# A change to a kernel

A Trainium2 kernel in raw Bass. Each change is traced through the code before it is run; then its result is given, and at the end why.

## The inputs

From the reference program:

~~~python
D_MODEL = 1024
BATCH = 1
SEQ = 256
DEPTH = 2
GRID_W = 64
CTX_LEN = 256
HEAD_DIM = 64
MIX_HEADS = D_MODEL // HEAD_DIM
A_Q_HEADS = MIX_HEADS // 2
A_KV_HEADS = A_Q_HEADS // 4
B_Q_HEADS = MIX_HEADS - A_Q_HEADS
B_KV_HEADS = B_Q_HEADS // 4
WINDOW = 128
BLOCK = 128
NA_ROWS = 8
NA_COLS = 16
NA_QCOLS = 16
NA_KCOLS = NA_QCOLS + NA_COLS
C_HEADS = D_MODEL // (2 * HEAD_DIM)
C_V_DIM = 2 * HEAD_DIM
D_FF = 4 * D_MODEL
ROPE_THETA = 10000.0
EPS = 1e-6
A_QW = A_Q_HEADS * HEAD_DIM
A_KVW = A_KV_HEADS * HEAD_DIM
B_QW = B_Q_HEADS * HEAD_DIM
B_KVW = B_KV_HEADS * HEAD_DIM
EVEN_WIDTHS = (A_QW, A_KVW, A_KVW, B_QW, B_KVW, B_KVW)
EVEN_IN = A_QW + 2 * A_KVW + B_QW + 2 * B_KVW
EVEN_OUT = A_QW + B_QW
C_QKW = C_HEADS * 2 * HEAD_DIM
C_VW = C_HEADS * C_V_DIM
ODD_IN = 2 * C_QKW + C_VW
MLA_HEADS = D_MODEL // 2 // HEAD_DIM
MLA_NOPE = 64
MLA_ROPE = 32
MLA_QK = MLA_NOPE + MLA_ROPE
MLA_V = HEAD_DIM
Q_LORA = 3 * D_MODEL // 8
KV_LORA = D_MODEL // 4
Q_BLOCK = 128
def setup_inputs(seed=0):
    out = dict(first_inputs(seed))
    for name, value in second_inputs(seed + 1).items():
        if name != "x":
            out[name + "_2"] = value
    return out
def setup_inputs(seed=0):
    import zlib
    import numpy as np
    out = dict(_drawn_inputs(seed))
    spreads = {}
    factors = {'norm1_g': 3.989,
     'a_sink': 8.0,
     'b_rpb': 8.0,
     'lam_q1': 8.0,
     'subln_g': 3.911,
     'attn_norm_2': 4.921,
     'g_cq_2': 8.0,
     'g_ckv_2': 8.0,
     'g_mla_q_2': 8.0,
     'g_mla_k_2': 8.0,
     'g_dil_q_2': 8.0,
     'g_dil_k_2': 8.0,
     'ffn_norm_2': 2.846,
     'conv_b_2': 5.841}
    for name, (base, spread) in spreads.items():
        noise = np.random.default_rng([zlib.crc32(name.encode()), seed]).standard_normal(out[name].shape)
        drawn = base * np.exp(spread * noise) if base else spread * noise
        out[name] = jnp.asarray(drawn.astype(out[name].dtype))
    for name, factor in factors.items():
        out[name] = (out[name] * factor).astype(out[name].dtype)
    return out
~~~

## The kernel

This version passes the check below. Parts that the changes do not touch are left out, as marked.

~~~python
from contextlib import ExitStack
import math
import numpy as np
import concourse.bass as bass
from concourse import mybir
F32 = mybir.dt.float32
F32R = mybir.dt.float32r
I32 = mybir.dt.int32
ALU = mybir.AluOpType
ACT = mybir.ActivationFunctionType
AX_X = mybir.AxisListType.X
P = 128
D = 1024
KT = D // P
# ... lines 15 to 17 left out
PW = 256
BANKS = 7
ROW_BANK = 7
RAW = 6
SPLIT = 4
# ... lines 23 to 32 left out
FF_PAIRS = FF_T // 2
# ... lines 34 to 41 left out
ROWS = {}
# ... lines 43 to 47 left out
ROWS_W = _at
CONST = {}
_at = 0
for _name, _w in (("ident", P), ("cos", TB * HD), ("sin", TB * HD), ("window", 384), ("near", 64), ("inv_freq", 16),
                  ("flip", P)):
    CONST[_name] = _at
    _at += _w
CONST_W = _at
GROUPS = 4
# ... lines 57 to 63 stand in the diff
    c[:, 0:128] = np.eye(P, dtype=f)
    inv = (np.float64(10000.0) ** (-np.arange(16) / 16)).astype(f)
    t = np.arange(N)
    ar = (t // GRID_W).astype(f)[:, None] * inv
    ac = (t % GRID_W).astype(f)[:, None] * inv
    ang = np.concatenate([ar, ar, ac, ac], 1)
    sign = np.tile(np.repeat(np.array([-1, 1], f), 16), 2)
    for b in range(TB):
        rows = slice(b * P, (b + 1) * P)
# ... lines 73 to 91 left out
class Chunk:
    def __init__(self, n, name, layer, k0, kts, c0, cols, kt_lo, col_lo, direct):
        self.n, self.name, self.layer, self.k0, self.kts, self.c0, self.cols = n, name, layer, k0, kts, c0, cols
        self.kt_lo, self.col_lo = kt_lo, col_lo
        self.direct = direct
        self.users = []
        self.s = self.pool = self.low = None
class Unit:
    def __init__(self, kind, key, layer=0, panel=None, n=0, t=None, tb=0, i=0, g=0, c=0, up=0, ft=None, what=None,
                 job=None, map=0, wide=False, rope=False, src=None, dst=None, kts=0, width=0, name=None, gain=None,
                 shift=None, scale=None, gate=None, group=None, four=None, st=None):
        self.kind, self.key, self.layer, self.panel = kind, key, layer, panel
# ... lines 104 to 106 left out
        self.shift, self.scale, self.gate, self.group = shift, scale, gate, group
        self.st = st
        self.four = four
        self.u = None
        self.chunks, self.splits = [], []
def plan():
    units, panels, index = [], [], {}
    def add(kind, key=None, **fields):
        x = Unit(kind, key, **fields)
        units.append(x)
        if key is not None:
            index[key] = x
        return x
# ... lines 120 to 127 stand in the diff
                if n is not None:
                    yield dict(kind="ada_row", layer=layer, n=n, i=i, four=members,
                               pan=("ada_w", layer, 0, KT, n * PW))
                if g and i == 0:
                    yield dict(kind="ada", layer=layer, n=groups[g - 1][0], four=groups[g - 1])
    def put(d):
        d = dict(d)
        pan = d.pop("pan", None)
        if pan is not None:
            d["panel"] = panel(*pan)
        x = add(d.pop("kind"), d.pop("key", None), **d)
# ... lines 139 to 148 stand in the diff
        for d in () if name == "n1" and layer == 0 else between:
            put(d)
        if dst == "AT" and not (name == "n1" and layer == 0):
            add("apply", layer=layer, i=0, kts=kts, st=index[("stat", name, layer)])
    def factored(name, layer, gain, width=N):
        return Unit("stat", ("stat", name, layer), name=name, layer=layer, width=width, gain=gain, src="H", dst="RAW",
                    kts=KT)
    def prepare(st, n):
        add("prep", ("prep", st.name, st.layer, n), layer=st.layer, n=n, st=st)
    def statistic(st):
        units.append(st)
        index[st.key] = st
    def attention(jobs, fill=()):
        fill = list(fill)
        put_in = 0
        fours = four_count
        size = 1 if jobs[0].get("maps", 1) == 2 else 2
        steps = [jobs[i:i + size] for i in range(0, len(jobs), size)]
        n = len(steps)
        for i in range(n + (3 if size == 2 else 4)):
            for j in steps[i - 2] if size == 1 and 0 <= i - 2 < n else ():
                add("mix", ("mix", j["j"]), job=j)
            for j in steps[i] if i < n else ():
                for m in range(j.get("maps", 1)):
                    add("score", ("score", j["j"], m), map=m, job=j)
            for j in steps[i - 2] if 0 <= i - 2 < n else ():
                if j["keys"] == 512:
                    add("turn_p", ("turn_p", j["j"]), job=j, four=[j])
                elif j is steps[i - 2][0]:
                    x = add("turn_p", ("turn_p", j["j"]), job=j, four=steps[i - 2])
                    index[("turn_p", steps[i - 2][1]["j"])] = x
            for j in steps[i] if i < n else ():
                for m in range(j.get("maps", 1)):
                    add("soft", job=j, st=index[("score", j["j"], m)])
            if size == 1 and 0 <= i - 3 < n:
                add("value", ("value", jobs[i - 3]["j"]), job=jobs[i - 3])
            if size == 2 and i % 2 == 0 and 0 <= i - 4 < n:
                four = steps[i - 4] + steps[i - 3]
                x = add("value", ("value", four[0]["j"]), job=four[0], four=four, c=fours[0])
                fours[0] += 1
                for j in four:
                    j["of"] = x
            while put_in < len(fill) and put_in * n < (i + 1) * len(fill):
                put(fill[put_in])
                put_in += 1
        if size == 2:
            add("flush", ("flush", jobs[0]["layer"]), layer=jobs[0]["layer"])
# ... lines 196 to 201 left out
    def mlp(layer, wide, later=(), first=None, after=None):
        def hidden_units(g, ns):
            for n in ns:
                pan = first if first is not None and g + n == 0 else panel("mlp_w1", layer, 0, KT, g * D + n * PW)
                for t in ((0, 1) if wide else (None,)):
                    add("relu2", ("relu2", layer, g, n, t), layer=layer, g=g, n=n, t=t, panel=pan, wide=wide)
        ahead = 0 if wide else 1
        hidden_units(0, range(4))
        for d in later:
            put(d)
        for g in range(4):
            if g < 3:
                hidden_units(g + 1, range(ahead))
            for n in range(4):
                pan = panel("mlp_w2", layer, g * D, KT, n * PW)
                for t in (0, 1):
                    add("resid", ("resid", "mlp", layer, n, t), layer=layer, n=n, g=g, t=t, panel=pan, wide=wide,
                        src="HID", gate=5, kts=KT, group=("relu2", layer, g))
                if after is not None and g == 3 and n:
                    prepare(after, n - 1)
            if g < 3:
                hidden_units(g + 1, range(ahead, 4))
    def project_out(name, layer, gate, wide, after=None):
        for n in range(4):
            pan = panel(name, layer, 0, KT, n * PW)
            for t in (0, 1):
                add("resid", ("resid", name, layer, n, t), layer=layer, n=n, t=t, panel=pan, wide=wide,
                    src="OT", gate=gate, kts=KT, group=None)
            if after is not None and n:
                prepare(after, n - 1)
    def row(n):
        add("ada_row", layer=0, n=n, i=0, four=[n], panel=panel("ada_w", 0, 0, KT, n * PW))
    def sums(*ns):
        for n in ns:
            put(dict(kind="ada", layer=0, n=n, four=[n]))
# ... lines 237 to 240 left out
    st = units[-1]
# ... lines 242 to 245 left out
    first = panel("even_w_in", 0, 0, KT, 0)
# ... lines 247 to 255 left out
    add("ahead", i=0, panel=first)
# ... lines 257 to 262 left out
    for n in range(6):
# ... lines 264 to 266 left out
        pan = panel("even_w_in", 0, 0, KT, n * PW) if n else first
        add("tok", ("tok", 0, n, 0), layer=0, n=n, tb=0, panel=pan, rope=n < 3)
        add("tok", ("tok", 0, n, 2), layer=0, n=n, tb=2, panel=pan, rope=False)
    for ft in (0, 1, 2, 3, 8, 9, 4, 5, 6, 7, 10, 11):
        add("turn", ("turn", 0, ft), layer=0, ft=ft)
    jobs = []
    for kind in "AB":
        for h in range(0, 8, 2):
            for b in range(TB):
# ... lines 276 to 290 stand in the diff
            pan = panel("odd_w_in", 0, 0, KT, n * PW) if n else first
            add("tok", ("tok", 1, n, 0), layer=1, n=n, tb=0, panel=pan, rope=part < 2)
            if part:
                add("tok", ("tok", 1, n, 2), layer=1, n=n, tb=2, panel=pan, rope=False)
        for d in turns:
            put(d)
        turns = []
    for i in range(4):
        add("turn", ("turn", 1, "q", i), layer=1, ft=("q", i))
# ... lines 300 to 312 stand in the diff
        add("rstd", ("rstd", "attn", l), layer=l, st=st)
        for n in range(3):
            pan = panel("w_in_2", l, 0, KT, n * PW, PW if n < 2 else 160)
            add("latent", ("latent", l, n), layer=l, n=n, panel=pan)
        add("turn_r", ("turn_r", l), layer=l, st=st)
        if l == 0:
            add("final", ("final",), st=st)
        def dil(n):
            add("dil", ("dil", l, n), layer=l, n=n, panel=panel("w_in_2", l, 0, KT, 672 + n * PW))
        def turns(what):
# ... lines 323 to 328 left out
        def mkv(n):
            add("mkv", ("mkv", l, n), layer=l, n=n, panel=panel("w_ukv_2", l, 0, KVT, n * PW))
# ... lines 331 to 335 left out
        for n in range(3):
            add("mq", ("mq", l, n), layer=l, n=n, panel=panel("w_uq_2", l, 0, QLT, n * PW))
# ... lines 338 to 348 left out
        turns("dq")
        dil(3)
        post("dk")
        turns("mq")
        dil(4)
        tail("dk")
        turns("mk")
        dil(5)
        turns("dk")
        attention([job(kind=k, layer=2 + l, h=h + i, b=b, keys=256) for k in "MN" for h in range(0, 8, 2)
# ... lines 359 to 362 left out
        def ffn_up(g, pairs):
            for i in pairs:
                n = 4 * g + i
                for up in (0, 1):
                    pan = panel("w_up_2", l, 0, KT, (up * FF_PAIRS + n) * PW)
                    add("conv", ("conv", l, g, i, up), layer=l, n=n, i=i, g=g, up=up, panel=pan, c=l * FF_PAIRS + n)
        after = factored("attn", 1, "attn_norm") if l == 0 else None
        ffn_up(0, range(4))
        for g, pairs in enumerate(groups):
            if g + 1 < len(groups):
                ffn_up(g + 1, range(1))
            for n in range(4):
                pan = panel("w_down_2", l, g * D, 2 * pairs, n * PW)
                for t in (0, 1):
                    add("resid", ("resid", "ffn", l, n, t), layer=l, n=n, g=g, t=t, panel=pan, wide=False, src="HID",
                        gate=None, kts=2 * pairs, group=("conv", l, g))
                if after is not None and g == len(groups) - 1 and n:
                    prepare(after, n - 1)
            if g + 1 < len(groups):
                ffn_up(g + 1, range(1, groups[g + 1]))
        st = after
    u = 0
    count = dict(mod=0, square=0, scaled=0, hid=0, rot=0, rope=0, post=0, conv=0, comb=0, sumsq=0, mid=0, rstd=0, nm=0,
                 statn=0, sums=0, relu=0, ada_row=0, ada=0, ada_group=0)
    chunks, of_panel = [], []
    for name, layer, k0, kts, c0, cols in panels:
        mine = []
        direct = name in ("ada_w", "w_uq_2", "w_ukv_2")
        if name in ("w_uq_2", "w_ukv_2"):
            parts = [(0, kts, 0, cols)]
        elif name in ("ada_w", "even_w_in", "odd_w_in") or (name == "w_in_2" and c0 >= 2 * PW):
# ... lines 394 to 396 left out
        for kt_lo, kn, col_lo, cn in parts:
            chunks.append(Chunk(len(chunks), name, layer, k0 + kt_lo * P, kn, c0 + col_lo, cn, kt_lo, col_lo, direct))
            mine.append(chunks[-1])
        of_panel.append(mine)
    for pos, x in enumerate(units):
        if x.kind not in ("ada_row", "ahead", "post", "tail", "apply", "mix", "soft", "flush", "prep", "rstd", "final", "near"):
            x.u = u
            u += 1
        if x.panel is not None:
            x.chunks = of_panel[x.panel]
            if x.wide or x.kind == "resid":
                x.chunks = x.chunks[x.t:x.t + 1]
            for c in x.chunks:
                c.users.append(pos)
        if x.kind == "ada_row":
# ... lines 412 to 414 left out
        if x.kind in ("ada_row", "ada"):
# ... lines 416 to 427 left out
        if x.kind == "relu2" or (x.kind == "conv" and x.up):
            x.hid = count["hid"]
            count["hid"] += 1
            if x.kind == "relu2":
                x.relu = count["relu"]
                count["relu"] += 1
        elif x.kind == "tok" and x.rope:
# ... lines 435 to 442 left out
        if x.kind == "conv":
            x.conv = count["conv"]
            count["conv"] += 1
# ... lines 446 to 448 left out
    split = [c for c in chunks if not c.direct]
    tails = {("even_w_out", 0): ("value", jobs[-8]["j"]), ("even_w_out", 1): ("flush", 0),
             ("even_w_out", 2): ("resid", "even_w_out", 0, 0, 0), ("even_w_out", 3): ("resid", "even_w_out", 0, 0, 1),
             ("odd_w_out", 0): ("mix", last_heads[-2]["j"]), ("odd_w_out", 1): ("mix", last_heads[-1]["j"]),
             ("odd_w_out", 2): ("turn_o", 1, 2), ("odd_w_out", 3): ("turn_o", 1, 3)}
    at, lows = -1, [0, 0]
    for i, c in enumerate(split):
        c.s = i
        if i >= SPLIT:
            at = max(at, split[i - SPLIT].users[-1])
        before = [d for d in chunks[:max(0, c.n - RAW + 1)] if d.direct]
        loaded = before[-1].users[-1] if before else -1
# ... lines 461 to 467 stand in the diff
            at = max(at, units.index(index[tails[c.name, c.c0 // P]]))
        put_at = at
        after = units[at + 1]
        if after.kind == "stat" and after.dst == "AT" and at >= 0:
            if after.width == 2 * N or units[at].splits:
                put_at += 1
        else:
            while put_at + 2 < c.users[0] and units[put_at + 1].kind in ("stat", "apply", "prep"):
                put_at += 1
        at = put_at
        assert at < c.users[0]
# ... lines 479 to 481 left out
        if at < 0:
            at = 0
        units[at].splits.append(c)
    return units, chunks, index
def two_block_kernel(nc, A, out_h):
    units, chunks, index = plan()
# ... lines 488 to 490 left out
    with ctx:
# ... lines 492 to 504 left out
        HID = sb("HID", [P, 2, KT, 2 * N], F32R)
        rest_of_tok = sb("rest_of_tok", [P, 10240 - 2 * KT * 2 * N])
        PR = sb("PR", [P, 4, 512])
# ... lines 508 to 517 left out
        MOD = sb("MOD", [P, 2, 48, 2])
        GS = sb("GS", [P, 2, KT, 2])
        CS = sb("CS", [P, KT, GW + 2 * GROUPS - 2])
        ADR = sb("ADR", [P, 2, PW])
        ADS = sb("ADS", [P, GROUPS, 2, 2])
# ... lines 523 to 561 left out
        bank_filled = sem("bank_filled")
# ... lines 563 to 616 left out
        vstep = sem("vstep")
# ... lines 618 to 622 left out
        def consumed(eng, u):
            eng.wait_ge(bank_drained[u % BANKS], u // BANKS + 1)
# ... lines 625 to 664 left out
        def norm_dst(x, kt, lo, hi):
            if x.dst == "AT":
                return WORK[:, kt, lo:hi]
            if x.dst == "H":
                return H[:, kt, lo:hi]
            return CQ[:, kt + (QLT if x.dst == "CKV" else 0), lo:hi]
# ... lines 671 to 677 left out
        split_chunks = [c for c in chunks if not c.direct]
        turn_os = [x for x in units if x.kind == "turn_o"]
        fours = [x for x in units if x.kind == "value" and x.four]
# ... lines 681 to 683 left out
        ada_turns = [x for x in units if x.kind == "ada"]
        relus = [x for x in units if x.kind == "relu2"]
# ... lines 686 to 696 left out
        conv_hid = [index[("conv", x.layer, x.key[2], x.i, 1)].hid for x in units if x.kind == "conv"]
        diff_jobs = [x.job for x in units if x.kind == "value" and x.job["kind"] == "D"]
        total = 0
        for x in stats_by_n:
            if x.dst == "AT":
                x.scaled_at = []
                for kt in range(KT):
                    x.scaled_at.append(total)
                    total += 1 if x.shift is not None and x.width == 2 * N and kt % 2 else x.width // N
# ... lines 706 to 732 left out
        def score_waits(x):
# ... lines 734 to 743 left out
            return [index[("turn", j["layer"]) + key].u for key in keys]
# ... lines 745 to 754 left out
        def value_waits(j):
            h, kind, l = j["h"], j["kind"], j["layer"]
            if kind == "D":
                return [index[("tok", 1, 8 + h // 2, tb)].u for tb in (0, 2)]
# ... lines 759 to 762 left out
            return [index[("tok", 0, 5 if kind[-1] == "B" else 2, tb)].u for tb in (0, 2)]
# ... lines 764 to 768 left out
        def turned_to(x):
# ... lines 770 to 773 left out
            if x.ft[0][0] == "m":
                at = (8 if x.ft[0] == "mk" else 0) + 2 * x.ft[1]
                return QT[0:QK, :].rearrange("p (k a t) -> p k a t", a=2, t=N)[:, at:at + 2, 1, :]
# ... lines 777 to 783 left out
        def turn_pairs(x, b):
# ... lines 785 to 797 left out
            for c in range(2):
                for tb in range(TB):
                    lo = c * N + tb * P
                    if what[0] == "m":
                        src = (MQ if what == "mq" else MK)[:, tb, 2 * i + c, :]
                        out.append((b[0:QK, lo:lo + P], src))
                    else:
                        c0 = (512 if what == "dk" else 0) + (2 * i + c) * P
                        out.append((b[:, lo:lo + P], DQKV[:, tb, c0:c0 + P]))
            return out
        def turn_waits(pe, x):
            if x.layer == 0:
                n = x.ft // 2 if x.ft < 4 else 3 + (x.ft - 4) // 2 if x.ft < 8 else 2 if x.ft < 10 else 5
                of = [index[("tok", 0, n, 0)], index[("tok", 0, n, 2)]]
            elif x.layer == 1:
                what, i = x.ft
                of = [index[("tok", 1, i, 0)]] if what == "q" else [index[("tok", 1, 4 + i // 2, tb)] for tb in (0, 2)]
            else:
                pe.wait_ge(post_done, index[("post", x.layer - 2, x.ft[0])].post + 1)
                of = []
            for y in of:
                if y.rope:
                    pe.wait_ge(rope_done, y.rot + 1)
                else:
                    consumed(pe, y.u)
# ... lines 823 to 825 left out
        def turned_four(x):
            j = x.job
            slot = (PT0 if j["layer"] == 0 else PT2)[:, j["of"].c % 2, :].rearrange("p (t q) -> p t q", q=N)
            at = 4 * (j["h"] % 2) if len(x.four) == 1 else 0
            return slot[:, at:at + 4, j["b"] * P:j["b"] * P + P]
# ... lines 831 to 837 left out
        def four_to(x, part):
            kind = x.job["kind"]
            ft = x.job["h"] // 2 + (4 if kind[-1] in "BN" else 0)
            lo = N if kind[0] == "C" else 0
            return AT[:, part, ft, lo:lo + N]
# ... lines 843 to 856 left out
        def resid_wait(pe, x, kt):
            if x.group is None:
                layer = {"even_w_out": 0, "odd_w_out": 1, "w_out_2": 2 + x.layer}[x.key[1]]
                if layer == 1:
                    consumed(pe, index[("turn_o", layer, kt // 2)].u)
                else:
                    pe.wait_ge(head_low, fours_done(layer, kt))
            elif x.group[0] == "relu2":
# ... lines 865 to 883 left out
        def rstd_of(st):
            lo = N if st.key == ("stat", "attn", 0) else 0
# ... lines 886 to 934 left out
        def hidden(x, part):
# ... lines 936 to 938 left out
            lo = x.g % 2 * N
# ... lines 940 to 975 left out
        first = stats_by_n[0]
        first.squared = 0
        @block.sync
        def _(sp):
            sp.dma_start(PAR[:, :], A["pack"]).then_inc(pack_in, 16)
            for n, c in enumerate(chunks):
# ... lines 982 to 986 left out
                if n >= RAW:
                    old = chunks[n - RAW]
                    if old.name == "ada_w":
                        sp.wait_ge(panel_read, units[old.users[-1]].c + 1)
# ... lines 991 to 1004 left out
        def _(pool):
# ... lines 1006 to 1029 left out
            for i, (name, wid) in enumerate((("g_mla_q", QK), ("g_mla_k", QK), ("g_dil_q", HD), ("g_dil_k", HD))):
                for l in range(2):
                    at = ROWS[name] + l * wid
                    for half in range(1 if wid == QK else 2):
                        pool.dma_start(GC[HD * half:HD * half + HD, i, l:l + 1],
                                       A["rows"][at:at + HD].rearrange("(c o) -> c o", o=1)).then_inc(columns_in, 16)
# ... lines 1036 to 1078 left out
        def _(act):
# ... lines 1080 to 1103 left out
            def norm_highs(x, tiles):
                for kt in tiles:
                    for v, at, lo, hi in norm_parts(x, kt):
                        act.wait_ge(scaled, at)
# ... lines 1108 to 1131 left out
            for pos, x in enumerate(units):
                k = x.kind
                b = bank[:, x.u % BANKS, :] if x.u is not None else None
                if k == "ada_row":
                    if x.n == x.four[-1]:
# ... lines 1137 to 1139 left out
                        copy(ADR[:, x.g % 2, :], bank[:, ROW_BANK, 0:PW]).then_inc(rows_copied, 1)
# ... lines 1141 to 1144 left out
                elif k == "prep":
                    st = x.st
                    lo, hi = raw_cols(st)
# ... lines 1148 to 1345 left out
                elif k == "post":
                    src, sq, wid, heads = post_views(x)
                    for y in post_units(x) + ([index[("turn_k", x.layer)]] if x.what == "mk" else []):
                        consumed(act, y.u)
# ... lines 1350 to 1359 left out
                elif k == "conv":
# ... lines 1361 to 1363 left out
                    if x.conv >= 4:
                        act.wait_ge(hid_ready, conv_hid[x.conv - 4] + 1)
# ... lines 1366 to 1375 left out
                    if not x.up:
                        consumed(act, x.u)
                        nc.scalar.activation(PT[:, x.c % 2, :], PR[:, x.conv % 4, :], ACT.Tanh, scale=0.5)\
# ... lines 1379 to 1381 left out
                    if not x.up and late is not None:
                        hidden_high(late)
                        late = None
                if late is not None and units[pos + 1].kind != late.kind:
# ... lines 1386 to 1393 left out
                if k != "conv" or last_hidden(pos):
                    high_parts(x)
        @block.vector
        def _(dve):
# ... lines 1398 to 1405 left out
            cs = CS[:, :, 2 * GROUPS - 2:2 * GROUPS]
# ... lines 1407 to 1472 left out
            def scales(x, kt, n):
                consumed(dve, index[("ada", x.layer, 4 * x.scale + (kt + n) // 2 - 1)].u)
                g = par(x.gain, KT * x.layer + kt, n).rearrange("p (a b) -> p a b", b=1)
                m = KT * x.scale + kt
                step(V.scalar_tensor_tensor(GS[:, x.n % 2, kt:kt + n, :], MOD[:, x.layer, m:m + n, :], 1.0,
                                            g.broadcast_to([P, n, 2]), ALU.add, ALU.mult))
                settle()
            def norm_tiles(x, tiles):
                parts = x.width // N
                for kt in tiles:
                    if x.dst == "AT" and whole(x, kt):
                        V.tensor_tensor(WORK[:, kt, :], H[:, kt, :], RSTD[:, x.n % 2, :], ALU.mult).then_inc(scaled, 1)
                    for v in range(0 if x.dst == "AT" and whole(x, kt) else parts):
                        s = GS[:, x.n % 2, kt, v:v + 1] if x.scale is not None else gain_ap(x, kt)
# ... lines 1487 to 1499 left out
            def max_and_scale(x, j, b):
                i = x.nm % 4
                m, keys = MX[:, i:i + 1], j["keys"]
                if j["kind"] in "AB" or j["kind"] == "N":
                    first = M1[:, i:i + 1]
                    if keys == 512:
                        step(V.tensor_reduce(first, b[:, N:512], AX_X, ALU.max))
# ... lines 1507 to 1514 left out
                    step(V.tensor_tensor_reduce(b[:, 0:N], b[:, 0:N], tab, 1.0, first if keys == 512 else -3.0e38,
# ... lines 1516 to 1519 left out
                if x.nm >= 4:
                    consumed(dve, scores[x.nm - 4].u)
# ... lines 1522 to 1536 left out
            for pos, x in enumerate(units):
                k = x.kind
                b = bank[:, x.u % BANKS, :] if x.u is not None else None
                drained = bank_drained[x.u % BANKS] if x.u is not None else None
                if k == "ada":
                    filled(dve, x.u)
                    n = len(x.four)
                    bias = par("ada_b", 48 * x.layer + 2 * x.n, 2 * n).rearrange("p (a b) -> p a b", b=1)
                    if x.c:
                        consumed(dve, ada_turns[x.c - 1].u)
                    for t in range(2):
                        parts = b[:, t * P:(t + 1) * P].rearrange("p (g r) -> p r g", g=GROUPS)[:, 0:2 * n, :]
# ... lines 1549 to 1551 left out
                    V.tensor_tensor(MOD[:, x.layer, 2 * x.n:2 * x.n + 2 * n, :],
# ... lines 1553 to 1569 left out
                elif k == "prep":
                    st = x.st
                    lo, hi = raw_cols(st)
                    for kt in prep_tiles(x):
                        dve.wait_ge(raw_high, st.raw + kt + 1)
                        V.scalar_tensor_tensor(AT[:, 1, kt, lo:hi], H[:, kt, 0:N], raw_gain(st, kt),
                                               AT[:, 0, kt, lo:hi].bitcast(F32), ALU.mult, ALU.subtract)\
                            .then_inc(mod_ready, 1)
                elif k == "rstd":
# ... lines 1579 to 1595 left out
                    consumed(dve, st.u)
# ... lines 1597 to 1611 left out
                elif k == "stat":
# ... lines 1613 to 1620 left out
                    if x.scale is not None and x.n:
# ... lines 1622 to 1628 left out
                    consumed(dve, x.u)
                    if x.dst != "AT":
                        norm_tiles(x, range(x.kts))
                elif k == "apply":
                    if x.st.n == 0:
                        consumed(dve, index[("ada", 0, x.i)].u)
                        scales(x.st, 2 * x.i, 2)
                    norm_tiles(x.st, tiles_of(x))
                elif k == "tok" and x.rope:
                    filled(dve, x.u)
                    cols = PW if not (x.layer == 0 and x.n == 2) else P
# ... lines 1640 to 1654 left out
                    if cols == P:
                        for tb in range(TB):
                            step(V.tensor_copy(f(tb, x.n * PW + P, P), src[:, tb, P:PW]))
                    for tb in range(TB):
                        ins = V.tensor_tensor(f(tb, x.n * PW, cols).rearrange("p (n c) -> p n c", c=HD),
# ... lines 1660 to 1664 left out
                elif k == "turn":
                    if x.key == ("turn", 0, 0):
# ... lines 1667 to 1674 left out
                elif k == "turn_o":
                    if x.key == ("turn_o", 1, 0):
# ... lines 1677 to 1694 left out
                elif k == "mix":
                    s1, s2 = (index[("score", x.job["j"], m)] for m in (0, 1))
                    consumed(dve, s1.u)
                    consumed(dve, s2.u)
# ... lines 1699 to 1707 left out
                elif k == "turn_p" and x.job["kind"] != "D":
                    y = x.job["of"]
                    if x.four[-1] is y.four[-1]:
                        for j in y.four:
                            consumed(dve, index[("score", j["j"], 0)].u)
# ... lines 1713 to 1719 left out
                elif k == "value" and x.four or k == "flush":
# ... lines 1721 to 1738 left out
                elif k == "relu2":
                    if x.relu == 0:
                        mla_angles()
                    elif x.relu == 1:
                        gains_into_tables()
                    consumed(dve, x.u)
                    r = PR[:, x.relu % 4, :]
                    V.tensor_tensor(r, r, r, ALU.mult).then_inc(sq_ready, 1)
                    if late is not None:
                        hidden_low(late)
                    late = x
# ... lines 1750 to 1755 stand in the diff
                            settle()
                        if x.gate is None:
                            ins = V.tensor_tensor(h, b[:, v * N:(v + 1) * N], h, ALU.add)
# ... lines 1759 to 1765 stand in the diff
                        else:
                            ins.then_inc(drained, 1)
                elif k == "post":
                    src, sq, wid, heads = post_views(x)
                    dve.wait_ge(post_square, x.post + 1)
                    if x.post:
                        dve.wait_ge(post_rstd, x.post)
                    V.tensor_reduce(SS[:, :], sq, AX_X, ALU.add).then_inc(post_sum, 1)
# ... lines 1774 to 1811 left out
                elif k == "conv":
                    o = conv_out(x)
                    dve.wait_ge(mid_ready, x.conv + 1)
# ... lines 1815 to 1829 left out
                    if x.up:
                        gate = PR[:, (x.conv - 1) % 4, :]
                        up = PR[:, x.conv % 4, :]
                        dve.wait_ge(tanh_ready, x.c + 1)
                        step(V.scalar_tensor_tensor(gate, PT[:, x.c % 2, :], 1.0, gate, ALU.add, ALU.mult))
                        settle()
                        consumed(dve, x.u)
                        V.scalar_tensor_tensor(up, up, 0.5, gate, ALU.mult, ALU.mult).then_inc(sq_ready, 1)
                        late = x
                    elif late is not None:
                        hidden_low(late)
                        late = None
                if late is not None and units[pos + 1].kind != late.kind:
                    hidden_low(late)
                    late = None
                if (k != "conv" or last_hidden(pos)) and not (k == "stat" and x.dst == "AT"):
                    low_parts(dve, V, x, 0)
        @block.tensor
        def _(pe):
# ... lines 1849 to 1857 left out
            def of_chunk(x, view, kt, c0, w):
                for c in x.chunks:
                    if c.kt_lo <= kt < c.kt_lo + c.kts and c.col_lo <= c0 < c.col_lo + c.cols:
                        at = (kt - c.kt_lo) * c.cols + c0 - c.col_lo
                        return view(c)[:, at:at + w]
            def exact(x, kt, c0, w):
                return of_chunk(x, chunk_raw, kt, c0, w)
            def split_product(out, x, kts, c0, w, other, weights_stay, ready, at=None, opens=True, stops=True):
                for kt in range(kts) if at is None else at:
# ... lines 1867 to 1874 left out
            def keep_busy(n, x=None):
                at = ROW_BANK if x is None else x.u % BANKS
                for _ in range(n):
                    nc.tensor.transpose(bank[:, at, 0:P], ident, ident)
# ... lines 1879 to 1895 left out
            def summed_tiles(x):
                return [0] + list(range(x.summed, KT)) if x.kts == KT else list(range(x.kts))
            def tiles_left(x):
                return {0: summed_tiles(x), 1: [KT - 1], 2: [KT - 2, KT - 1]}[x.late_tiles]
            def bank_free(x):
                if x.u >= BANKS:
                    consumed(pe, x.u - BANKS)
# ... lines 1903 to 1907 left out
            def first_read(x, c, kt):
                for w in x.chunks:
                    if w.kt_lo == kt and (c == 0 if x.kind == "tok" else x.wide or w.col_lo == c * P):
                        chunk_ready(w)
            def column_product(x, c, kt, opens=True):
                first_read(x, c, kt)
                if x.kind == "tok":
                    t0 = (x.tb + c) * P
                    return split_product(bank[:, x.u % BANKS, c * PW:(c + 1) * PW], x, KT, 0, PW,
                                         lambda kt, part: AT[:, part, kt, t0:t0 + P], False,
                                         lambda kt: tile_normed(pe, x.norm, kt), [kt], opens, opens or c == 1)
                w = 2 * N if x.wide else N
                return split_product(bank[:, x.u % BANKS, c * N:c * N + w], x, KT, (x.t if x.wide else c) * P, P,
                                     lambda kt, part: AT[:, part, kt, 0:w], True,
                                     lambda kt: tile_normed(pe, x.norm, kt), [kt], opens, opens or c == 1)
            def open_bank(x):
                chunk_ready(x.chunks[0])
                MM(bank[:, x.u % BANKS, :], Z[:, :], chunk_part(x.chunks[0], 0)[:, 0:512], start=True, stop=False)
            def columns_of(x):
# ... lines 1927 to 1933 stand in the diff
                            bank_free(of)
                        if kt == 0 and of.kind == "tok":
                            open_bank(of)
                        if 0 <= kt < KT:
                            for c in columns_of(of):
                                last = column_product(of, c, kt, of.kind != "tok")
                            if kt == KT - 1:
                                last.then_inc(bank_filled, 1)
# ... lines 1942 to 1948 stand in the diff
                        last = column_product(x, c, kt, False)
                    if kt == KT - 1:
                        last.then_inc(bank_filled, 1)
                    if kt % 2:
                        column_product(y, 0, kt // 2)
                for kt in range(KT // 2, KT):
                    column_product(y, 0, kt)
                for kt in range(KT):
                    last = column_product(y, 1, kt)
                last.then_inc(bank_filled, 1)
            def hidden_wait(x, kt, c):
                if x.key[1] == "ffn" and x.g == 2 and x.n == c == 0 and kt == 4:
                    keep_busy(TURNS_HIDDEN)
                resid_wait(pe, x, kt)
            first_of = {}
            for pos, x in enumerate(units):
                if x.kind == "stat" and x.dst == "AT":
                    n = 3 if x.width == 2 * N else 2
                    users = [y for y in units[pos:] if y.kind in ("tok", "relu2", "conv")][:n if x.n else 2]
                    first_of[users[0]] = users if x.n else []
            ahead = [index[("tok", 0, 0, tb)] for tb in (0, 2)]
            together = {y for users in first_of.values() for y in users} | set(ahead)
            held = {}
            for pos, x in enumerate(units):
                if x.kind == "score" and len(x.splits) > 2:
                    held[index[("score", x.job["j"] + 3, 0)]] = TURNS_SCORE
                elif x.kind in ("soft", "value", "score") and any(c.name == "odd_w_out" for c in x.splits):
                    held[next(y for y in units[pos:] if y.kind == "turn_p")] = TURNS_SPLIT * len(x.splits)
            for layer in range(1, 4):
                jobs = [x for x in units if x.kind == "turn_p" and x.job["layer"] == layer]
                if layer == 1:
                    held.update({x: TURNS_TAIL for x in jobs[-2:]})
                if layer > 1:
                    held[jobs[0]] = TURNS_FIRST
            held[index[("turn_o", 1, 0)]] = TURNS_HEADS
            held[index[("tok", 1, 8, 0)]] = TURNS_TAIL
            for l in range(2):
                held[index[("turn", 2 + l, "mq", 0)]] = TURNS_POST
            for pos, x in enumerate(units):
                if x.kind == "ahead":
                    for kt in range(2 * x.i, 2 * x.i + 2):
                        for of in ahead:
                            if kt == 0:
                                bank_free(of)
                                open_bank(of)
                            for c in range(2):
                                last = column_product(of, c, kt, False)
                            if kt == KT - 1:
                                last.then_inc(bank_filled, 1)
                if x.kind == "ada_row":
                    if x.i == 0 and x.g:
                        pe.wait_ge(rows_copied, x.g)
                    if x.layer == 0 and x.n in (3, 7):
                        keep_busy(TURNS_ROW)
                    for c in x.chunks:
                        landed(pe, c)
                    at = 2 * GROUPS - 2 - 2 * x.i
                    for kt in range(KT):
                        j = kt % GROUPS
                        last = MM(bank[GW * j:GW * j + GW, ROW_BANK, 0:PW], CS[:, kt, at:at + GW], exact(x, kt, 0, PW),
                                  start=x.i == 0 and kt < GROUPS, stop=x.n == x.four[-1] and kt >= KT - GROUPS,
                                  tile_position=(0, GW * j))
                    last.then_inc(panel_read, 1)
                if x.u is None or x.kind == "stat" and x.dst == "RAW":
# ... lines 2013 to 2021 left out
                if x in held and k == "score":
                    keep_busy(held[x])
                bank_free(x)
                if x in held and k != "score":
                    keep_busy(held[x], x)
                for c in x.chunks:
                    chunk_ready(c)
                if k == "ada":
# ... lines 2030 to 2038 left out
                elif k == "stat":
                    if x.dst == "AT":
                        keep_busy(*((TURNS_SUM,) if x.n else (TURNS_OPEN, x)))
                    last = sums_of(x, tiles_left(x))
                elif k in ("tok", "dil"):
                    for tb in range(2):
                        t0 = ((x.tb if k == "tok" else 0) + tb) * P
                        last = split_product(b[:, tb * PW:(tb + 1) * PW], x, KT, 0, PW,
                                             lambda kt, part: AT[:, part, kt, t0:t0 + P], False,
                                             normed if k == "tok" else lambda kt: None)
                elif k == "turn_r":
                    consumed(pe, x.st.u)
# ... lines 2051 to 2067 left out
                elif k == "turn_k":
                    consumed(pe, index[("latent", x.layer, 2)].u)
# ... lines 2070 to 2072 left out
                elif k in ("mq", "mkv"):
# ... lines 2074 to 2076 left out
                    for tb in range(TB):
                        last = kloop(b[:, tb * PW:(tb + 1) * PW],
                                     [(CQ[:, base + kt, tb * P:(tb + 1) * P], exact(x, kt, 0, PW))
# ... lines 2080 to 2085 left out
                elif k == "score":
                    q, key = score_operands(x)
                    for w in score_waits(x):
                        consumed(pe, w)
                    last = MM(b[:, 0:x.job["keys"]], q, key, start=True, stop=True)
                elif k == "turn_p":
                    for i, j in enumerate(x.four):
# ... lines 2093 to 2095 left out
                        else:
                            consumed(pe, s.u)
# ... lines 2098 to 2101 left out
                elif k == "value" and x.four:
                    for j in x.four:
                        consumed(pe, index[("turn_p", j["j"])].u)
                    for j in x.four[0:2]:
                        for w in value_waits(j):
                            consumed(pe, w)
                    tiles = x.job["keys"] // P
                    for t in range(tiles):
                        for i in range(2):
                            MM(bank[HD * i:HD * i + HD, x.u % BANKS, 0:N], values_of(x.four[i])[t], turned_pair(x, i, t),
# ... lines 2112 to 2118 left out
                elif k == "value":
                    j = x.job
                    consumed(pe, index[("turn_p", j["j"])].u)
                    for w in value_waits(j):
                        consumed(pe, w)
# ... lines 2124 to 2127 left out
                elif k == "turn_o":
                    for w in turn_o_waits(x):
                        consumed(pe, w)
# ... lines 2131 to 2134 left out
                elif k in ("relu2", "conv", "resid"):
# ... lines 2136 to 2138 left out
                    lo = x.g % 2 * N if act_in is HID and not x.wide else 0
                    after = units[(pos + 1) % len(units)]
                    early = k == "resid" and after.kind == "stat" and after.late_tiles
                    for c, i in enumerate((x.t,) if x.wide or k == "resid" else (0, 1)):
                        for tiles in ([range(6), range(6, KT)] if early else [range(kts)]):
                            if tiles[0]:
                                bank_free(after)
                                sums_of(after, summed_tiles(after)[:-early])
                            if k == "resid" and not x.wide:
                                last = joined_product(b.rearrange("p (a t) -> p a t", a=2), x, tiles,
                                                      lambda kt: act_in[:, :, kt, lo:lo + w], lambda kt: hidden_wait(x, kt, x.t))
                                continue
                            last = split_product(b[:, c * N:c * N + w], x, kts, i * P, P,
                                                 lambda kt, part: act_in[:, part, kt, lo:lo + w], True,
                                                 (lambda kt: hidden_wait(x, kt, c)) if k == "resid" else normed, tiles)
                last.then_inc(bank_filled, 1)
_WEIGHTS = ("ada_w", "even_w_in", "even_w_out", "odd_w_in", "odd_w_out", "mlp_w1", "mlp_w2", "w_in_2", "w_uq_2",
# ... lines 2156 to 2189 left out
~~~

## The check

Each version is built for the chip and then run in the instruction-level simulator with its race detector on. The run must end, and the outputs must be finite and agree with the reference within bounds. A version can fail by a data race, a semaphore race, a deadlock, NaN or inf, wrong values, a read of memory that it has not written, or a refusal by the build. The simulator fills memory that was never written with NaN and refuses most reads of bytes that still belong to an earlier tile.

## Change 1, to the kernel above

~~~diff
--- before.py
+++ after.py
@@ -57,7 +57,7 @@
 GW = P // GROUPS
 TURNS_OPEN, TURNS_ROW, TURNS_SUM, TURNS_SCALE = 30, 10, 6, 26
 TURNS_HIDDEN, TURNS_HEADS, TURNS_TAIL, TURNS_POST, TURNS_FIRST = 28, 22, 6, 22, 12
-TURNS_SCORE, TURNS_SPLIT = 18, 10
+TURNS_SCORE, TURNS_SPLIT, TURNS_BESIDE = 18, 10, 14
 def constants():
     f = np.float32
     c = np.zeros((P, CONST_W), f)
@@ -120,8 +120,8 @@
     def panel(name, layer, k0, kts, c0, cols=PW):
         panels.append((name, layer, k0, kts, c0, cols))
         return len(panels) - 1
-    def ada(layer, chunks, size=GROUPS):
-        ns = [4 * c + i for c in chunks for i in range(4)]
+    def ada(layer, lo, hi, size=GROUPS):
+        ns = list(range(lo, hi))
         groups = [ns[i:i + size] for i in range(0, len(ns), size)]
         for g, members in enumerate(groups + [[None]]):
             for i, n in enumerate(members):
@@ -139,10 +139,10 @@
         for n in x.four if x.kind == "ada" else ():
             index[("ada", x.layer, n)] = x
         return x
-    def ada_in_gap(*ns):
+    def ada_in_gap(layer, *ns):
         for i, n in enumerate(ns):
-            put(dict(kind="ada_row", layer=1, n=n, i=i, four=ns, pan=("ada_w", 1, 0, KT, n * PW)))
-        return [dict(kind="ada", layer=1, n=ns[0], four=ns)]
+            put(dict(kind="ada_row", layer=layer, n=n, i=i, four=ns, pan=("ada_w", layer, 0, KT, n * PW)))
+        return [dict(kind="ada", layer=layer, n=ns[0], four=ns)]
     def norm(name, layer, width, gain, shift=None, scale=None, src="H", dst="AT", kts=KT, between=()):
         add("stat", ("stat", name, layer), name=name, layer=layer, width=width, gain=gain, shift=shift, scale=scale,
             src=src, dst=dst, kts=kts)
@@ -276,15 +276,15 @@
                 jobs += [job(kind=kind, layer=0, h=h + i, b=b, keys=512) for i in range(2)]
             for b in range(TB):
                 jobs += [job(kind="C" + kind, layer=0, h=h + i, b=b, keys=256) for i in range(2)]
-    attention(jobs, list(ada(0, (2, 3, 4, 5))) + list(ada(1, (0, 1))))
+    attention(jobs, list(ada(0, 8, 21)) + list(ada(1, 0, 8)))
     project_out("even_w_out", 0, 2, True)
     norm("n2", 0, 2 * N, "norm2_g", shift=3, scale=4)
     first = panel("mlp_w1", 0, 0, KT, 0)
-    turns = ada_in_gap(8, 9)
+    turns = ada_in_gap(0, 21, 22, 23)
     mlp(0, True, turns, first)
     norm("n1", 1, 2 * N, "norm1_g", shift=0, scale=1)
     first = panel("odd_w_in", 0, 0, KT, 0)
-    turns = ada_in_gap(10, 11)
+    turns = ada_in_gap(1, 8, 9, 10)
     for i in range(4):
         for part in range(3):
             n = 4 * part + i
@@ -300,13 +300,15 @@
         for h in (2 * i, 2 * i + 1):
             add("turn", ("turn", 1, "k", h), layer=1, ft=("k", h))
     last_heads = [job(kind="D", layer=1, h=h, b=b, keys=512, maps=2) for h in range(8) for b in range(TB)]
-    attention(last_heads, list(ada(1, (3, 4, 5))))
+    attention(last_heads, list(ada(1, 11, 21)))
     for i in range(4):
         add("turn_o", ("turn_o", 1, i), layer=1, ft=i)
     project_out("odd_w_out", 0, 2, False)
     norm("n2", 1, N, "norm2_g", shift=3, scale=4)
+    first = panel("mlp_w1", 1, 0, KT, 0)
+    turns = ada_in_gap(1, 21, 22, 23)
     st = factored("attn", 0, "attn_norm", 2 * N)
-    mlp(1, False, after=st)
+    mlp(1, False, turns, first, after=st)
     for l in range(2):
         prepare(st, 3)
         statistic(st)
@@ -461,7 +463,10 @@
         if loaded > at and before[-1].name != "ada_w":
             at = loaded
         elif loaded > at and c.name != "even_w_in":
-            at = min(loaded + 14, c.users[0] - 2)
+            at = c.users[0] - 2
+            while units[at].kind in ("relu2", "tok") and any(y.kind == "ada_row" for y in units[at - 3:at]):
+                at -= 1
+            at = min(loaded + 14, at)
         if c.name == "even_w_in" and c.c0 < 2 * PW:
             at = max(at, units.index(index[("apply", 0, 1 if c.c0 == 0 else 3)]))
         if (c.name, c.c0 // P) in tails:
@@ -1750,6 +1755,9 @@
                 elif k == "resid":
                     filled(dve, x.u)
                     kt = 2 * x.n + x.t
+                    of = 1 if x.key[1] == "odd_w_out" else x.layer
+                    if x.gate is not None:
+                        consumed(dve, index[("ada", of, 4 * x.gate + kt // 2)].u)
                     for v in range(2):
                         h = H[:, kt, v * N:(v + 1) * N] if x.wide else H[:, kt, 0:N]
                         if v and not x.wide:
@@ -1759,7 +1767,7 @@
                         else:
                             g = v if x.wide else 0
                             ins = V.scalar_tensor_tensor(h, b[:, v * N:(v + 1) * N],
-                                                         MOD[:, (1 if x.key[1] == "odd_w_out" else x.layer), x.gate * KT + kt, g:g + 1], h,
+                                                         MOD[:, of, x.gate * KT + kt, g:g + 1], h,
                                                          ALU.mult, ALU.add)
                         if v == 0:
                             step(ins)
@@ -1927,7 +1935,7 @@
                 return range(1) if x.wide else range(2)
             def side_by_side(x, y, z):
                 bank_free(x)
-                keep_busy(TURNS_SCALE, x)
+                keep_busy(TURNS_SCALE if x.kind == "conv" else TURNS_BESIDE, x)
                 for i in range(KT + 2):
                     for of, kt in ((x, i), (y, i), (z, i - 2)):
                         if kt == 0:
@@ -1942,7 +1950,7 @@
             def one_and_half(x, y):
                 for of in (x, y):
                     bank_free(of)
-                keep_busy(TURNS_SCALE, x)
+                keep_busy(TURNS_SCALE if x.kind == "conv" else TURNS_BESIDE, x)
                 open_bank(x)
                 for kt in range(KT):
                     for c in range(2):
~~~

### Trace

1. Hunks in order.
 - `TURNS_BESIDE` = 14 is a new constant.
 - `ada(layer, lo, hi)` takes a range of row numbers.
 - `ada_in_gap(layer, *ns)` takes a layer.
 - Layer 0 attention fill becomes rows 8..20 of layer 0 and 0..7 of layer 1. The mlp gap takes layer 0 rows 21..23, and the odd gap takes layer 1 rows 8..10.
 - Layer 1 attention takes 11..20. Rows 21..23 go to a new gap before `mlp(1, ...)`, which now gets `turns` and `first`.
 - The split placement rule changes (raw ring of 6, `SPLIT` = 4).
 - `resid` on DVE waits for its `ada` unit and uses `of` to index `MOD`.
 - Two `keep_busy` calls get 14 turns instead of 26 for tok and relu2.

2. Is every modulation row still produced once? A layer has 48 tiles, two per row, so rows 0..23. Layer 0: 0..7 come from the opening through `row` and `sums`, whose calls are left out and unchanged; then 8..20 and 21..23. Layer 1: 0..7, 8..10, 11..20, 21..23. Nothing is missing or doubled. Printed callers use the new signatures; lines 237 to 262 are not shown.

3. Does each reader come after its row in program order? Norm n2 of layer 0 uses shift 3 (rows 12..15) and scale 4 (16..19), both inside 8..20. Norm n1 of layer 1 uses rows 0..7, filled in attention 0. Gate 2 of `odd_w_out` uses rows 8..11: 8..10 in the odd gap, 11 in attention 1. Layer 1 n2 uses 12..19, inside 11..20. Gate 5 uses rows 20..23: row 20 sits in the fill. Rows 21..23 are summed by the `ada` unit which `for d in later: put(d)` places before the first `resid` of the mlp. All precede.

4. Odd group sizes. Range 8..20 is 13 rows: groups 4, 4, 4, 1. The generator yields row 20 with i=0, then `ada` of the third group, then through `[[None]]` the `ada` of `[20]`. Range 11..20 gives 4, 4, 2. For three rows, `at` = 6, 4, 2; `CS[:, kt, at:at+GW]` ends at 38 at most, the full width. Row i=0 has `start` for kt 0..3, one per 32-partition strip, and all 32 partitions of each strip are written. `stop` follows `x.four[-1]`. On DVE, n=3 takes 6 tiles: `parts[..., 0:6, :]`, bias 6 wide, `MOD` 42:48 for row 21. That is in bounds. For `[20]`, MOD 40:42 is written.

5. Can `ROW_BANK` be overwritten before its copy? `keep_busy` without x writes `ROW_BANK`. At `stat` it runs before the gap rows. The previous group's `ada` unit precedes that stat, and its transposes need `ADR`; the exact wait (2030 to 2038) is left out, but that unit is the same kind in every group. After the three new rows, only calls with x follow until the gap's `ada` unit. A new group waits `rows_copied` >= `x.g`. `side_by_side` and `one_and_half` pass x, so the bank written is that of x after `bank_free(x)`; 14 or 26 changes only the length.

6. The raw ring is the more delicate place. The part split for `ada_w` is on lines 394 to 396, not shown. If a panel is two chunks, three rows take six chunks, the whole ring. Take the layer 0 gap with rows at p..p+2, relu2 at p+3..p+10, `ada` at p+11. Chunks: F0,F1 = k,k+1; rows k+2..k+7; the second relu2 panel M2,M3 = k+8,k+9.
 M2 loads only after k+2, read by row 21 at p. The ring value of `at` is a resid before the stat, so `loaded` = p exceeds it. `at` = users[0]-2 = p+5-2 = p+3. Unit p+3 is relu2 and units[p:p+3] hold rows, so `at` = p+2, an ada_row, where the loop stops. min(p+14, p+2) = p+2, not before `loaded`. PE runs the first three relu2 units together at p+3 and needs M2: its split comes after unit p+2, whose only demand is that PE finish the rows. No cycle.
 M3: `loaded` = p, `at` stays p+2. M4: F0 user gives p+3, its row is p+1. M5: p+4. M6: M2 user p+5, its row p+2.

7. Same for the odd gap: tok(1,0,0) p+3, tok(1,4,0) p+4, tok(1,4,2) p+5. M2 has users[0]=p+4, so `at` = p+2, kind ada_row; no stepping. PE joins the first toks at p+3 and finds M2 and M3 split after p+2. M4 goes to p+3, before its user p+6. Layer 1 mlp, narrow: M2 user p+4, `at` p+2; M4 at p+3, user p+5; M6 at p+4, user p+6. `assert at < c.users[0]` holds each time.
 Do the rows themselves load? The last, k+7, waits for k+1 = F1, whose split sits at a resid before the stat. It is free. With one chunk per row the ring is looser: M5 then needs row 21 and is already placed at p+3 or later.

8. Are splits on an ada_row executed? ACT ends its loop body with `if k != "conv" or last_hidden(pos): high_parts(x)`, and DVE runs `low_parts` unless the unit is a stat into AT or a conv. An ada_row meets both conditions.

9. Attention tails. In layer 0, n=32 and the fill has 27 entries; the last row lands at i=29, while `("value", jobs[-8])` comes at i=32, so the max with `tails` decides. In layer 1, 13 entries over 16 steps put the last row at i=13, and `mix` of last_heads[-2] is at i=16, later than `loaded + 14`. Placement there is unchanged.

10. In the layer 1 mlp, `ada` now lies between relu2 units. DVE flushes `late` because `units[pos + 1].kind != late.kind`, so no hidden low part is lost; ACT has the same test. `g + n == 0` uses `first` only for the first panel, so no panel is allocated twice.

11. `resid`: `consumed(dve, index[("ada", of, 4 * x.gate + kt // 2)].u)`. Gate 5, kt 7 gives row 23; gate 2, kt 0 gives row 8. The `MOD` write and this read are both on VectorE, where, as the Trainium skill's VectorE page warns, program order does not make a read after write safe; this wait orders it. The awaited unit is earlier on DVE's own queue, so it cannot block for ever. `x.gate is None` skips the ffn resid.

12. Forecast. Nothing found fails. The riskiest new access is the split of the second panel after three rows fill the raw ring; the stepping loop with `min(loaded + 14, at)` puts it at p+2, after its load is freed and before PE joins the units. The gate read is closed by the added `consumed`. What remains open is left-out lines (the ACT side of `ada`, the part split). A pass is expected.

Verdict before the run: it passes the check (chance of passing: 85 in 100).

### Result

The version passed the check. It also gave the right result on a Trainium2 chip.

## Why change 1 passed

A near version failed with a data race:

~~~text
RaceCondition: Single-core race (core 0)
READ(MOD) without proper synchronization with prior op WRITE(MOD) which is DVE instruction #511, but this READ is only synchronized with DVE instructions through #510.
Prior Instruction I-5586 : DVE TensorTensor wait:S[vstep]>=224 out=[dt.float32@MOD_set+84:[[192, 128], [1, 12]]] in=[dt.float32@ADS_set:[[16, 128], [1, 12]], dt.float32@PAR_set+58:[[546, 128], [1, 6], [0, 2]]] op=AluOpType.add  update:S[bank_drained4]++1
[cut]
~~~

From that version to this one:

~~~diff
--- before.py
+++ after.py
@@ -1756,4 +1756,7 @@
                     filled(dve, x.u)
                     kt = 2 * x.n + x.t
+                    of = 1 if x.key[1] == "odd_w_out" else x.layer
+                    if x.gate is not None:
+                        consumed(dve, index[("ada", of, 4 * x.gate + kt // 2)].u)
                     for v in range(2):
                         h = H[:, kt, v * N:(v + 1) * N] if x.wide else H[:, kt, 0:N]
@@ -1765,5 +1768,5 @@
                             g = v if x.wide else 0
                             ins = V.scalar_tensor_tensor(h, b[:, v * N:(v + 1) * N],
-                                                         MOD[:, (1 if x.key[1] == "odd_w_out" else x.layer), x.gate * KT + kt, g:g + 1], h,
+                                                         MOD[:, of, x.gate * KT + kt, g:g + 1], h,
                                                          ALU.mult, ALU.add)
                         if v == 0:
~~~

The easiest place to break was the gate read in `resid`. Rows 21 to 23 of layer 0 now come from `turns = ada_in_gap(0, 21, 22, 23)`, whose `ada` unit sits directly before the first `resid` of `mlp(0, True, turns, first)`. That unit writes six tiles of `MOD`, 42 to 47, and signals only its bank's drain.

The near version's message fits: the write is at `MOD_set+84` with 12 elements, which is tile 42 times two columns and six tiles times two. It updates `bank_drained4`, and the reader was synchronised only through #510, not #511. The message does not print the reader. It is likely the gate 5 `resid` with kt 2, the first to use tile 42.

The added `consumed(dve, index[("ada", of, 4 * x.gate + kt // 2)].u)` waits for exactly that drain; kt 2 gives row 21. The rule comes from the message and from the VectorE skill page: queue order does not make a same-engine read after write safe.

In the kernel before the change, rows 20 to 23 were summed during attention. A later `ada` waits on its predecessor through `consumed(dve, ada_turns[x.c - 1].u)`, and the `settle()` in `scales` came between as well (its body is not printed, so its part is likely).

The trace in hindsight. The forecast was right. Step 11 decided it: it named the `MOD` write and gate read on one engine, the need for a wait, and the added `consumed`. Step 8 is too broad in one clause: the DVE condition `(k != "conv" or last_hidden(pos))` also runs `low_parts` at a conv for which `last_hidden(pos)` holds. That does not touch its conclusion about ada_row units. Recounted: 27 fill entries over 32 steps put the last row at i=29; 13 over 16 at i=13; `CS` ends at 38; row 23 serves gate 5, kt 7.

Step 12 ranked the ring and split placement as the riskiest access; the near run shows that the gate read was a place that really breaks. Steps 6 and 7 rest on two chunks per `ada_w` panel, which is left out, and step 5 leaves the PE side of `ada` unseen. The pass settles that neither deadlocks or races in the simulator.

To carry over. When a producer is moved to just before its reader on VectorE, check that a wait (for instance on the semaphore which that very write increments) or an explicit drain before the reader still covers the write, because waits by unrelated instructions that used to lie between them no longer cover it.
